# A change to a kernel

A Trainium2 kernel in raw Bass. Each change is traced through the code before it is run; then its result is given, and at the end why.

## The inputs

From the reference program:

~~~python
D_MODEL = 1024
BATCH = 1
SEQ = 1024
DEPTH = 2
DEC_BATCH = 8
DEC_SEQ = 1
PAST_LEN = 256
PAGE_SIZE = 128
N_MIXERS = 2
N_A_LAYERS = (DEPTH + 1) // 2
N_B_LAYERS = DEPTH // 2
WINDOWS = (128, 512, 2048)
DILATIONS = (1, 4, 16)
N_GROUPS = 3
A_HEADS = 8
A_HEAD_DIM = 64
A_BLOCK = 128
R_HEADS = 4
R_QK_DIM = D_MODEL // R_HEADS
R_V_DIM = 2 * R_QK_DIM
R_CHUNK = 128
FFN_HIDDEN = ((8 * D_MODEL + 3 * 256 - 1) // (3 * 256)) * 256
ROPE_THETA = 10000.0
EPS = 1e-6
kernel_name = "dilated_window_retention_hybrid_step"
_drawn_inputs = setup_inputs
def setup_inputs(seed: int = 0) -> dict:
    key = jax.random.key(seed)
    ks = jax.random.split(key, 24)
    f32 = jnp.float32
    def nrm(k, shape, scale):
        return scale * jax.random.normal(k, shape, f32)
    a_width = A_HEADS * A_HEAD_DIM
    r_in = R_HEADS * (2 * R_QK_DIM + 2 * R_V_DIM)
    return {
        "x_prompt": nrm(ks[0], (BATCH, SEQ, D_MODEL), 1.0),
        "x_sample": nrm(ks[1], (DEC_BATCH, DEC_SEQ, D_MODEL), 1.0),
        "cache_kv_g0": nrm(ks[2], (N_A_LAYERS, DEC_BATCH, min(WINDOWS[0], PAST_LEN), 2, A_HEADS, A_HEAD_DIM), 1.0),
        "cache_kv_g1": nrm(ks[3], (N_A_LAYERS, DEC_BATCH, min(WINDOWS[1], PAST_LEN), 2, A_HEADS, A_HEAD_DIM), 1.0),
        "cache_kv_g2": nrm(ks[4], (N_A_LAYERS, DEC_BATCH, min(WINDOWS[2], PAST_LEN), 2, A_HEADS, A_HEAD_DIM), 1.0),
        "state_retention": nrm(ks[5], (N_B_LAYERS, DEC_BATCH, R_HEADS, R_QK_DIM, R_V_DIM), 1.0),
        "mix_norm": 1.0 + nrm(ks[6], (DEPTH, D_MODEL), 0.1),
        "ffn_norm": 1.0 + nrm(ks[7], (DEPTH, D_MODEL), 0.1),
        "a_w_qkv": nrm(ks[8], (N_A_LAYERS, D_MODEL, N_GROUPS * 3 * a_width), D_MODEL ** -0.5),
        "a_q_norm": 1.0 + nrm(ks[9], (N_A_LAYERS, N_GROUPS, A_HEAD_DIM), 0.1),
        "a_k_norm": 1.0 + nrm(ks[10], (N_A_LAYERS, N_GROUPS, A_HEAD_DIM), 0.1),
        "a_w_o": nrm(ks[11], (N_A_LAYERS, a_width, D_MODEL), a_width ** -0.5),
        "r_w_in": nrm(ks[12], (N_B_LAYERS, D_MODEL, r_in), D_MODEL ** -0.5),
        "r_out_norm": 1.0 + nrm(ks[13], (N_B_LAYERS, R_HEADS, R_V_DIM), 0.1),
        "r_w_o": nrm(ks[14], (N_B_LAYERS, R_HEADS * R_V_DIM, D_MODEL), (R_HEADS * R_V_DIM) ** -0.5),
        "f_w_gate": nrm(ks[15], (DEPTH, D_MODEL, FFN_HIDDEN), D_MODEL ** -0.5),
        "f_w_up": nrm(ks[16], (DEPTH, D_MODEL, FFN_HIDDEN), D_MODEL ** -0.5),
        "f_w_down": nrm(ks[17], (DEPTH, FFN_HIDDEN, D_MODEL), FFN_HIDDEN ** -0.5),
    }
def setup_inputs(seed=0):
    import zlib
    import numpy as np
    out = dict(_drawn_inputs(seed))
    spreads = {}
    factors = {'a_q_norm': 2.956}
    for name, (base, spread) in spreads.items():
        noise = np.random.default_rng([zlib.crc32(name.encode()), seed]).standard_normal(out[name].shape)
        drawn = base * np.exp(spread * noise) if base else spread * noise
        out[name] = __import__('jax').numpy.asarray(drawn.astype(out[name].dtype))
    for name, factor in factors.items():
        out[name] = (out[name] * factor).astype(out[name].dtype)
    return out
~~~

## The kernel

This version passes the check below. Parts that the changes do not touch are left out, as marked.

~~~python
from contextlib import ExitStack
import concourse.bass as bass
from concourse import mybir
F32 = mybir.dt.float32
F32R = mybir.dt.float32r
ALU = mybir.AluOpType
ACT = mybir.ActivationFunctionType
AX = mybir.AxisListType
P = 128
D = 1024
KC = D // P
NS, NP = 8, 1024
T = NS + NP
TG = 3
TS = T // TG
MT = 1 + NP // P
UW = 2048
HC = UW // KC
G, H, DH = 3, 8, 64
AW = H * DH
RH, RQ, RV = 4, 256, 512
FF = 2816
FG = FF // HC
EPS = 1e-6
NB = 6
SLOTS = 3
CS = 3
RS = 4
QKV_J, WO_J, FFN_J, R1_J, RO_J = 6 * MT, 8 * TG, 12 + 8 * TG, 12 + 2 * MT + 12, 8 * TG
J_QKV = 0
J_WO = J_QKV + G * QKV_J
J_FFN0 = J_WO + WO_J
J_R1 = J_FFN0 + FG * FFN_J
J_RO = J_R1 + RH * R1_J
J_FFN1 = J_RO + RH * RO_J
U_QKV = 0
U_WO = U_QKV + 6 * G
U_FFN0 = U_WO + 3
U_R1 = U_FFN0 + 3 * FG
U_RO = U_R1 + 6 * RH
U_FFN1 = U_RO + 3 * RH
# ... lines 42 to 51 left out
def free(j, i=0, per=0):
    return i * (per // NB) + (j // NB + 1)
def drain(j, i=0, per=0):
    return i * (per // NB) + (j // NB + 2)
def tile_columns(m):
    return 0 if m == 0 else NS + P * (m - 1)
def trunk(nc, x, w, c, kv_cache, state_in, y, kv_p, kv_s, ret_p, ret_s, scratch):
    qkv_dram, acc_dram, q_dram, k_dram, v_dram, g_dram = scratch
    ctx = ExitStack()
    def sb(name, shape, dt=F32, scope=None):
        return (scope or ctx).enter_context(nc.sbuf_tensor(name, shape, dt))
    def sem(name):
        return ctx.enter_context(nc.semaphore(name))
    xT = sb("xT", [P, KC, T])
# ... lines 66 to 68 left out
    gains = sb("gains", [P, 4, KC])
    small = sb("small", [P, 2])
    epsb = small[:, 0:1]
# ... lines 72 to 82 stand in the diff
    ropeS = sb("ropeS", [P, MT, DH], scope=B)
    qkg = sb("qkg", [P, 2 * G, DH], scope=B)
    junk = sb("junk", [P, 2, HC], scope=B)
    ss = sb("ss", [P, 2, 4], scope=B)
    rq = sb("rq", [P, 2, 4], scope=B)
# ... lines 88 to 90 left out
    qs = sb("qs", [P, 4, DH], scope=B)
    ot = sb("ot", [P, NB, HC], scope=B)
    B.close()
# ... lines 94 to 106 stand in the diff
    bS = sb("bS", [P, 2, NS, H], scope=A)
    bl = sb("bl", [NS * H, 4], scope=A)
    B = ExitStack()
# ... lines 110 to 128 left out
    bV = sb("bV", [P, NS, 2, AW], scope=B2)
    B2.close()
    B.close()
    B = ExitStack()
# ... lines 133 to 140 left out
    A = ExitStack()
# ... lines 142 to 169 left out
    ps = ctx.enter_context(nc.psum_tensor("ps", [P, 8, 512], F32))
# ... lines 171 to 173 left out
    job_done = sem("job_done")
    drained = [sem(f"drained{b}") for b in range(NB)]
    x_loaded = [sem(f"x_loaded{t}") for t in range(TG)]
# ... lines 177 to 191 stand in the diff
    q_turned, k_turned, aq_ready, ak_ready = (sem(n) for n in ("q_turned", "k_turned", "aq_ready", "ak_ready"))
# ... lines 193 to 195 left out
    cb_loaded = [sem(f"cb_loaded{b}") for b in range(CS)]
# ... lines 197 to 203 stand in the diff
    r_loaded = [sem(f"r_loaded{b}") for b in range(RS)]
    k_up, kd_ready, rs_done, sT_ready, qd_ready, ro_done, up_done, st_ready = (
        sem(n) for n in ("k_up", "kd_ready", "rs_done", "sT_ready", "qd_ready", "ro_done", "up_done", "st_ready"))
    rsq_half, rsq_added = sem("rsq_half"), sem("rsq_added")
    rsq_ready, rsum_done, rroot_ready, rstep, y_ready, y_hi, y_lo = (
        sem(n) for n in ("rsq_ready", "rsum_done", "rroot_ready", "rstep", "y_ready", "y_hi", "y_lo"))
# ... lines 210 to 214 left out
    zl_step, zr_ready, zo_ready, zo_turned, zy_step, zy_hi, zy_lo = (
# ... lines 216 to 222 stand in the diff
        if n == 0:
            eng.wait_ge(x_loaded[t], 16)
            return
        if n == 1 or n == 3:
            j = (J_WO + WO_J if n == 1 else J_RO + RH * RO_J) - 1
        else:
            j = J_FFN0 + FG * FFN_J - 1 - 8 * (TG - 1 - t)
        for jj in range(j - NB + 1, j + 1):
# ... lines 231 to 242 stand in the diff
                    .then_inc(raw_loaded[s], 16)
            first = U_RO // SLOTS + 1
            mixing = U_WO // SLOTS + 1
# ... lines 246 to 250 left out
            for b in range(NS):
                k = b % 2
                pool.wait_ge(b_loaded[k], 16 * 8 * (b // 2 + 1))
# ... lines 254 to 260 stand in the diff
                load(h, 0, first)
                load(h, 1, first)
                for ch in range(8):
                    pool.wait_ge(rsq_ready, h * 8 + (ch + 1))
                    pool.tensor_tensor(rsq[:, 0:2, :], rsq[:, 0:2, :], rsq[:, 2:4, :], ALU.add).then_inc(rsq_half, 1)
# ... lines 266 to 278 stand in the diff
                sp.dma_start(xT[:, :, tok(t)], x[:, :, tok(t)]).then_inc(x_loaded[t], 16)
            with sp.Fori(0, G) as g:
# ... lines 281 to 350 left out
            for m in range(NP // P):
# ... lines 352 to 354 left out
                             acc_dram[:, m * P:(m + 1) * P, :].rearrange("g p n -> p g n")).then_inc(cb_loaded[m % CS], 16)
# ... lines 356 to 362 stand in the diff
                n = kv_p[g].shape[0]
                for s in range(2):
                    sp.dma_start(kv_p[g][:, s, :], qkv_dram[g, 1 + s, T - n:T, :]).then_inc(copied, 16)
# ... lines 366 to 369 left out
            with sp.Fori(0, RH) as h:
# ... lines 371 to 378 left out
                for u in range(2):
                    for m in range(MT):
# ... lines 381 to 384 left out
                        sp.dma_start(v_dram[bass.ds(h, 1), tile_columns(m):tile_columns(m) + rows,
                                            u * HC:(u + 1) * HC].rearrange("a t n -> (a t) n"),
                                     rw[0:rows, n % 4, 0:HC]).then_inc(rstored[n % 4], 16)
                        n += 1
                for u in range(2):
# ... lines 390 to 396 stand in the diff
                            n += 1
            for b in range(4):
                sp.wait_ge(rstored[b], 16 * (RH * 36 // 4 + 1))
            sp.wait_ge(job_done, J_RO)
            sp.dma_start(eye8[:, :, :], c["eye8"]).then_inc(table_loaded, 16)
            with sp.Fori(0, RH) as h:
# ... lines 403 to 444 left out
                sp.sem_inc(sp_gate, 1)
                sp.dma_start(ret_p[head, :, :].rearrange("a (f p) n -> (a p) f n", p=P), state[:, :, :]).then_inc(state_stored, 16)
            for t in range(TG):
# ... lines 448 to 456 stand in the diff
        @block.scalar
        def _(act):
            def cut_hi(u, jobs, i=0, per_u=0, per_j=0):
                s = u % SLOTS
                act.wait_ge(raw_loaded[s], i * (16 * (per_u // SLOTS)) + 16 * (u // SLOTS + 1))
                if jobs:
# ... lines 463 to 503 stand in the diff
                    cut_hi(U_QKV + u + 2, u * MT, g, 6, QKV_J)
                    for m in range(MT):
                        jj = u * MT + m
                        b = jj % NB
                        act.wait_ge(job_done, g * QKV_J + (jj + 1))
                        if u < 4:
                            k = jj % 2
                            bank = ps[:, b, 0:HC].rearrange("p (h d) -> p h d", h=4)
                            for h in range(4):
                                act.activation(junk[:, k, h * DH:(h + 1) * DH], bank[:, h, :], ACT.Square,
                                               accum_out=ss[:, k, h:h + 1]).then_inc(head_sq, 1)
# ... lines 515 to 527 stand in the diff
                    act.wait_ge(s_done, 2 * f)
                act.activation(aq[:, :, :], ps[:, 0, :].rearrange("p (c t) -> p c t", c=4), ACT.Copy).then_inc(aq_ready, 1)
# ... lines 530 to 570 left out
            act.activation(oH[:, :, 0:NS], ps[:, 5, 0:4 * NS].rearrange("p (c t) -> p c t", c=4), ACT.Copy).then_inc(b_oh, 1)
# ... lines 572 to 613 stand in the diff
                def y_cut(ch):
# ... lines 615 to 644 left out
                for u in range(3):
                    cut_hi(U_RO + u + 2, J_RO + (0, 9, 18)[u], h, 3, RO_J)
# ... lines 647 to 676 stand in the diff
            def unit_ready(u, i=0, per=0):
                pe.wait_ge(lo_ready[u % SLOTS], hi_ready_at(u, i, per))
                return u % SLOTS
            def tokens_stationary(s, m, b):
# ... lines 681 to 689 stand in the diff
                    s = unit_ready(u0 + a, i, per_u)
                    for t in OUT_ORDER:
                        for dl in range(len(tiles)):
# ... lines 693 to 695 left out
                            wv = [[x_[:, s, (dl * 4 + k) * P:(dl * 4 + k + 1) * P] for x_ in (wH, wL)] for k in range(4)]
                            passes(ps[:, b, 0:TS], wv, [[x_[:, k, tok(t)] for x_ in (oh, ol)] for k in range(4)])\
# ... lines 698 to 712 stand in the diff
# ... lines 713 to 781 left out
            for m in range(NP // P):
# ... lines 783 to 785 left out
                for p in range(4):
                    mm = pe.transpose(ps[:, m % 2, p * P:(p + 1) * P], cp[:, p * P:(p + 1) * P], ident[:, :])
# ... lines 788 to 794 stand in the diff
            pe.wait_ge(b_diag, 1)
            for p in range(4):
                mm = pe.matmul(ps[:, 5, p * NS:(p + 1) * NS], bA[:, p * P:(p + 1) * P], bE[:, :], start=True, stop=True)
# ... lines 798 to 813 stand in the diff
                    for d in range(KC):
                        b = bank_free(j, i, FFN_J)
                        wv = [[x_[:, s, k * D + d * P:k * D + (d + 1) * P] for x_ in (wH, wL)] for k in range(2)]
# ... lines 817 to 826 stand in the diff
                    if u in (2, 3):
                        for m in range(MT):
                            tokens_stationary(s, m, bank_free(J_R1 + jj, h, R1_J)).then_inc(job_done, 1)
# ... lines 830 to 840 stand in the diff
                    pe.wait_ge(drained[q], free(J_RO + q, h, RO_J))
# ... lines 842 to 888 left out
                def before(n):
# ... lines 890 to 893 left out
                    if n == 3:
# ... lines 895 to 897 left out
                        for e in range(4):
                            mm = pe.transpose(ps[:, 6, e * NS:(e + 1) * NS], zo[:, e * P:(e + 1) * P], ident[0:NS, 0:NS])
                        mm.then_inc(zo_turned, 1)
# ... lines 901 to 908 stand in the diff
            tt, ts, stt = dve.tensor_tensor, dve.tensor_scalar, dve.scalar_tensor_tensor
            def cut_lo(u, i=0, per_u=0):
                s = u % SLOTS
# ... lines 912 to 940 stand in the diff
                dve.sem_inc(stored[b], 16)
            for b in range(4):
                dve.sem_inc(rstored[b], 16)
            for b in range(RS):
# ... lines 945 to 953 stand in the diff
                        continue
                    for m in range(MT):
# ... lines 956 to 961 stand in the diff
                        dve.wait_ge(rope_step, steps + 1)
                        for h, done in enumerate((rope_step, rope_step, rope_step, drained[b])):
# ... lines 964 to 969 left out
                        for a in range(2):
                            tt(qs[:, :, a * 32:(a + 1) * 32], qn[:, :, (1 - a) * 32:(2 - a) * 32],
                               ropeS[:, m:m + 1, a * 32:(a + 1) * 32].broadcast_to([P, 4, 32]), ALU.mult).then_inc(rope_step, 1)
# ... lines 973 to 978 stand in the diff
# ... lines 979 to 1090 left out
            def out_drain(u0, j0, i=0, per_u=0, per_j=0):
                j = j0
                for a, tiles in enumerate(OUT_TILES):
                    cut_lo(u0 + a + 2, i, per_u)
                    for t in OUT_ORDER:
                        for d in tiles:
                            dve.wait_ge(job_done, i * per_j + (j + 1))
                            tt(xT[:, d, tok(t)], ps[:, j % NB, 0:TS], xT[:, d, tok(t)], ALU.add).then_inc(drained[j % NB], 1)
# ... lines 1099 to 1119 stand in the diff
                        if t < 2 and d == 3 and not last:
                            cut_lo(u0 + 3 + t, i, 3)
# ... lines 1122 to 1137 stand in the diff
                        steps = h * (6 * 3) + 3 * n
                        dve.wait_ge(job_done, h * R1_J + (j1 + 2))
# ... lines 1140 to 1147 left out
                        dve.wait_ge(drained[b2], drain(j1 + 1, h, R1_J))
                        dve.wait_ge(drained[b1], drain(j1, h, R1_J))
# ... lines 1150 to 1157 stand in the diff
                def y_rest(ch):
# ... lines 1159 to 1210 left out
                tt(zy[:, 1, :, :], zy[:, 0, :, :], zg[:, :, :], ALU.mult).then_inc(zy_step, 1)
                dve.wait_ge(zy_hi, h + 1)
# ... lines 1213 to 1219 stand in the diff
def weight_units(a_w_qkv, a_w_o, r_w_in, r_w_o, f_w_gate, f_w_up, f_w_down):
# ... lines 1221 to 1239 left out
    for c0 in range(0, 3 * G * AW, HC):
# ... lines 1241 to 1244 left out
        for c0 in (h * RQ, D + h * RQ, 2 * D + h * RV, 2 * D + h * RV + HC, 4 * D + h * RV, 4 * D + h * RV + HC):
# ... lines 1246 to 1334 left out
~~~

## The check

Each version is built for the chip and then run in the instruction-level simulator with its race detector on. The run must end, and the outputs must be finite and agree with the reference within bounds. A version can fail by a data race, a semaphore race, a deadlock, NaN or inf, wrong values, a read of memory that it has not written, or a refusal by the build. The simulator fills memory that was never written with NaN and refuses most reads of bytes that still belong to an earlier tile. The race detector takes semaphore waits and drains, with what follows from them, as order. Queue order serves between TensorE's matmuls and transposes, except in the row-tile case below; on another engine it does not order a compute instruction's write after an earlier compute instruction's read, whatever the distance. It also counts as data races, when nothing orders them, two engines on one PSUM bank and 32-partition quadrant, reads included; two matmuls from different row tiles of one tiling mode into one bank and quadrant; and two Pool instructions in which different Q7 cores both read or both write the same 16 partitions, the cores being counted from each operand's start partition. A wait on an engine's compute instruction covers its earlier compute instructions. Most reads of SBUF or PSUM bytes last written under another tensor's name are refused, padding included.

## Change 1, to the kernel above

~~~diff
--- before.py
+++ after.py
@@ -72,11 +72,12 @@
     eps64 = small[:, 1:2]
     ones = sb("ones", [P, P])
     ident = sb("ident", [P, P])
+    tokn = sb("tokn", [P, 4, MT])
     A = ExitStack()
     hH = sb("hH", [P, KC, T], F32R, A)
     hL = sb("hL", [P, KC, T], F32R, A)
     sq = sb("sq", [P, 4, TS], scope=A)
-    un = sb("un", [P, 4, TS], scope=A)
+    acc = sb("acc", [P, T], scope=A)
     rt = sb("rt", [P, TG, TS], scope=A)
     B = ExitStack()
     ropeC = sb("ropeC", [P, MT, DH], scope=B)
@@ -94,13 +95,14 @@
     B = ExitStack()
     hidH = sb("hidH", [P, 2, T], F32R, B)
     hidL = sb("hidL", [P, 2, T], F32R, B)
-    gs = sb("gs", [P, 3, TS], scope=B)
-    us = sb("us", [P, 2, TS], scope=B)
+    gt = sb("gt", [P, 3, TS], scope=B)
+    ur = sb("ur", [P, 3, TS], scope=B)
     B.close()
     B = ExitStack()
     cosR = sb("cosR", [P, T], scope=B)
     sinR = sb("sinR", [P, T], scope=B)
     rw = sb("rw", [P, 4, 2 * TS], scope=B)
+    un = sb("un", [P, 4, TS], scope=B)
     B.close()
     A.close()
     A = ExitStack()
@@ -177,15 +179,18 @@
     const_loaded = sem("const_loaded")
     table_loaded = sem("table_loaded")
     ones_set = sem("ones_set")
-    table_ready = sem("table_ready")
+    gains_loaded = sem("gains_loaded")
     sq_ready, sq_used, sum_done = sem("sq_ready"), sem("sq_used"), sem("sum_done")
     root_ready, recip_ready = sem("root_ready"), sem("recip_ready")
-    normed, h_hi, h_lo = sem("normed"), sem("h_hi"), sem("h_lo")
+    h_hi, h_lo = sem("h_hi"), sem("h_lo")
+    ms_done, e_ready, tok_root, tok_ready = sem("ms_done"), sem("e_ready"), sem("tok_root"), sem("tok_ready")
     head_sq, root_q = sem("head_sq"), sem("root_q")
     rope_step, rope_done = sem("rope_step"), sem("rope_done")
     stored = [sem(f"stored{b}") for b in range(NB)]
+    gs_ready, us_ready = sem("gs_ready"), sem("us_ready")
     hid_hi, hid_ready = sem("hid_hi"), sem("hid_ready")
     rrope_step, rrope_done = sem("rrope_step"), sem("rrope_done")
+    turned_scaled, gate_ready = sem("turned_scaled"), sem("gate_ready")
     rstored = [sem(f"rstored{b}") for b in range(4)]
     aqk_loaded = [sem(f"aqk_loaded{b}") for b in range(QS)]
     av_loaded = [sem(f"av_loaded{b}") for b in range(QS)]
@@ -197,7 +202,7 @@
     c_max, c_step, cm_done, cw_exp, co_ready, co_turned, o_hi, o_lo = (sem(n) for n in ("c_max", "c_step", "cm_done", "cw_exp", "co_ready", "co_turned", "o_hi", "o_lo"))
     b_loaded = [sem(f"b_loaded{b}") for b in range(2)]
     b_prod, b_red = sem("b_prod"), sem("b_red")
-    bv_loaded = [sem(f"bv_loaded{b}") for b in range(NS)]
+    bv_loaded = [sem(f"bv_loaded{b}") for b in range(NS // 2)]
     b_scored, b_turned, b_step, b_exp, b_pturned, b_masked, b_pv, b_diag, b_out, b_oh, b_ol = (
         sem(n) for n in ("b_scored", "b_turned", "b_step", "b_exp", "b_pturned", "b_masked", "b_pv",
                          "b_diag", "b_out", "b_oh", "b_ol"))
@@ -216,7 +221,6 @@
         sem(n) for n in ("zl_step", "zr_ready", "zo_ready", "zo_turned", "zy_step", "zy_hi", "zy_lo"))
     state_stored = sem("state_stored")
     copied = sem("copied")
-    y_stored = sem("y_stored")
     def hi_ready_at(u, i=0, per=0):
         return i * (per // SLOTS) + (u // SLOTS + 1)
     def norm_x_wait(eng, n, t):
@@ -231,12 +235,28 @@
             eng.wait_ge(drained[jj % NB], drain(jj))
     def tok(t):
         return slice(t * TS, (t + 1) * TS)
+    def sum_index(n, t):
+        return (n - 1) * TG + t
+    def sum_bank(n, t):
+        return 6 + sum_index(n, t) % 2
     with nc.Block() as block:
         @block.gpsimd
         def _(pool):
             for s in range(SLOTS):
-                pool.wait_ge(x_loaded[min(s, 1)], 16)
+                if s:
+                    pool.wait_ge(x_loaded[s - 1], 16)
                 pool.dma_start(raw[:, s, :], w[s]).then_inc(raw_loaded[s], 16)
+            def square_sums(n):
+                for t in range(TG):
+                    for k in range(1, KC):
+                        a = (n * TG + t) * KC + k
+                        pool.wait_ge(sq_ready, a + 1)
+                        if k == 1:
+                            pool.tensor_tensor(acc[:, tok(t)], sq[:, (a - 1) % 4, :], sq[:, a % 4, :], ALU.add).then_inc(sq_used, 2)
+                        else:
+                            pool.wait_ge(sq_used, a)
+                            pool.tensor_tensor(acc[:, tok(t)], acc[:, tok(t)], sq[:, a % 4, :], ALU.add).then_inc(sq_used, 1)
+            square_sums(0)
             def load(r, s, before=0):
                 pool.wait_ge(lo_ready[s], r + before)
                 pool.dma_start(raw[:, s, :], w[bass.ds(r * SLOTS + (before * SLOTS + s), 1)].rearrange("a p n -> (a p) n"))\
@@ -254,7 +274,16 @@
                 for tl, n in ((0, P), (1, 83)):
                     pool.tensor_tensor(bK[0:n, k, tl, :], bK[0:n, k, tl, :], bQ[0:n, k, tl, :], ALU.mult).then_inc(b_prod, 1)
             load(mixing, 2)
-            with pool.Fori(mixing + 1, first) as r:
+            square_sums(1)
+            second = U_R1 // SLOTS + 1
+            with pool.Fori(mixing + 1, second) as r:
+                for s in range(SLOTS):
+                    load(r, s)
+            load(second, 0)
+            load(second, 1)
+            square_sums(2)
+            load(second, 2)
+            with pool.Fori(second + 1, first) as r:
                 for s in range(SLOTS):
                     load(r, s)
             with pool.Fori(0, RH) as h:
@@ -266,13 +295,15 @@
                     pool.wait_ge(rsq_half, h * 8 + (ch + 1))
                     pool.tensor_tensor(rsq[:, 0, :], rsq[:, 0, :], rsq[:, 1, :], ALU.add).then_inc(rsq_added, 1)
                 load(h, 2, first)
+            square_sums(3)
             with pool.Fori(first + RH, UNITS // SLOTS) as r:
                 for s in range(SLOTS):
                     load(r, s)
         @block.sync
         def _(sp):
             sp.dma_start(xT[:, :, tok(0)], x[:, :, tok(0)]).then_inc(x_loaded[0], 16)
-            for dst, src in ((gains[:, :, :], c["gains"]), (small[:, :], c["small"]), (ident[:, :], c["ident"]),
+            sp.dma_start(gains[:, :, :], c["gains"]).then_inc(gains_loaded, 16)
+            for dst, src in ((small[:, :], c["small"]), (ident[:, :], c["ident"]),
                              (ropeC[:, :, :], c["ropeC"]), (ropeS[:, :, :], c["ropeS"]), (qkg[:, :, :], c["qkg"])):
                 sp.dma_start(dst, src).then_inc(const_loaded, 16)
             for t in range(1, TG):
@@ -356,7 +387,7 @@
                 if m >= 1:
                     for b in (range(2) if m == 1 else range(m, m + 1)):
                         for part, tl, src in cache_rows(b, 1):
-                            sp.dma_start(bV[part, b, tl, :], src).then_inc(bv_loaded[b], 16)
+                            sp.dma_start(bV[part, b, tl, :], src).then_inc(bv_loaded[b // 2], 16)
             for g in range(G):
                 sp.dma_start(kv_s[g][:, 0:kv_s[g].shape[1] - 1, :], kv_cache[g][:, 1:, :]).then_inc(copied, 16)
             for g in range(G):
@@ -390,7 +421,7 @@
                     for t in range(TG):
                         for f in range(2):
                             jj = 12 + 2 * MT + u * 6 + t * 2 + f
-                            sp.wait_ge(drained[jj % NB], drain(J_R1 + jj, h, R1_J))
+                            sp.wait_ge(gate_ready, h * 12 + (u * 6 + t * 2 + f + 1))
                             sp.sem_inc(sp_gate, 1)
                             sp.dma_start(g_dram[bass.ds(h, 1), :, 2 * u + f, tok(t)].rearrange("a p t -> (a p) t"),
                                          rw[:, n % 4, 0:TS]).then_inc(rstored[n % 4], 16)
@@ -448,9 +479,8 @@
                 last = J_FFN1 + FG * FFN_J - KC * (TG - 1 - t)
                 for jj in range(last - NB, last):
                     sp.wait_ge(drained[jj % NB], drain(jj))
-                sp.dma_start(y[:, :, tok(t)], xT[:, :, tok(t)]).then_inc(y_stored, 16)
-            sp.wait_ge(y_stored, 16 * TG)
-            sp.wait_ge(copied, 16 * (G + 4 * G))
+                sp.dma_start(y[:, :, tok(t)], xT[:, :, tok(t)]).then_inc(copied, 16)
+            sp.wait_ge(copied, 16 * (G + 4 * G + TG))
             sp.wait_ge(state_stored, 16 * (RH + 1))
             for k in range(RS):
                 sp.wait_ge(z_stored[k], 16 * (RH * NS // RS + 1))
@@ -463,41 +493,25 @@
                     act.wait_ge(job_done, i * per_j + jobs)
                 act.activation(wH[:, s, :], raw[:, s, :], ACT.Copy).then_inc(hi_ready[s], 1)
             def norm(n):
-                def squares(t, ks):
-                    if ks[0] == 0:
-                        norm_x_wait(act, n, t)
-                    for k in ks:
+                for t in range(TG):
+                    norm_x_wait(act, n, t)
+                    if n == 0 and t == 0:
+                        act.wait_ge(gains_loaded, 16)
+                    for k in range(KC):
+                        act.activation(hH[:, k, tok(t)], xT[:, k, tok(t)], ACT.Copy, scale=gains[:, n, k:k + 1]).then_inc(h_hi, 1)
+                    if n == 0 and t < 2:
+                        cut_hi(t, 0)
+                    for k in range(KC):
                         a = (n * TG + t) * KC + k
                         if a >= 4:
                             act.wait_ge(sq_used, a - 3)
                         act.activation(sq[:, a % 4, :], xT[:, k, tok(t)], ACT.Square).then_inc(sq_ready, 1)
-                def root(t):
-                    b = 6 + (n * TG + t) % 2
-                    if n == 0:
-                        act.wait_ge(const_loaded, 96)
-                    else:
-                        act.wait_ge(table_ready, n)
-                    act.wait_ge(sum_done, n * TG + t + 1)
-                    act.activation(rt[:, t, :], ps[:, b, 0:TS], ACT.Sqrt, bias=epsb, scale=1.0 / D).then_inc(root_ready, 1)
-                if n:
-                    act.wait_ge(root_ready, n * TG)
-                    act.activation(rt[:, 0, 0:1], small[:, 0:1], ACT.Sqrt).then_inc(table_ready, 1)
-                squares(0, range(KC))
-                for t in range(TG):
-                    if t + 1 < TG:
-                        squares(t + 1, range(2))
-                    root(t)
-                    if t + 1 < TG:
-                        squares(t + 1, range(2, KC))
-                    if n == 0 and t < 2:
-                        cut_hi(t, 0)
-                for t in range(1, TG):
-                    for k in range(KC):
-                        a = (n * TG + t) * KC + k
-                        act.wait_ge(normed, a + 1)
-                        act.activation(hH[:, k, tok(t)], un[:, a % 4, :], ACT.Copy).then_inc(h_hi, 1)
+            def root(n, t):
+                act.wait_ge(sum_done, sum_index(n, t) + 1)
+                act.activation(rt[:, t, :], ps[:, sum_bank(n, t), 0:TS], ACT.Sqrt, bias=epsb, scale=1.0 / D).then_inc(root_ready, 1)
             norm(0)
-            with act.Fori(0, G) as g:
+            act.wait_ge(const_loaded, 80)
+            def qkv_group(g, first):
                 for u in range(6):
                     if u == 0:
                         act.wait_ge(drained[NB - 1], free(NB - 1, g, QKV_J))
@@ -515,13 +529,22 @@
                             act.wait_ge(head_sq, g * (16 * MT) + 4 * (jj + 1))
                             if jj >= 2:
                                 act.wait_ge(rope_done, g * (4 * MT) + (jj - 1))
+                            if first and u == 0 and m % 3 == 0:
+                                act.wait_ge(e_ready, 2 * (m // 3 + 1))
                             if u < 2:
-                                act.activation(rq[:, k, :], ss[:, k, :], ACT.Sqrt, bias=eps64, scale=1.0).then_inc(root_q, 1)
+                                act.activation(rq[:, k, :], ss[:, k, :], ACT.Sqrt, bias=tokn[:, 1, m:m + 1], scale=1.0).then_inc(root_q, 1)
                             else:
-                                act.activation(rq[:, k, :], ss[:, k, :], ACT.Sqrt, bias=epsb, scale=1.0 / DH).then_inc(root_q, 1)
+                                act.activation(rq[:, k, :], ss[:, k, :], ACT.Sqrt, bias=tokn[:, 0, m:m + 1], scale=1.0 / DH).then_inc(root_q, 1)
                         else:
                             act.wait_ge(stored[b], g * (16 * (QKV_J // NB)) + 16 * (jj // NB + 1))
-                            act.activation(ot[:, b, :], ps[:, b, 0:HC], ACT.Copy).then_inc(drained[b], 1)
+                            act.activation(ot[:, b, :], ps[:, b, 0:HC], ACT.Copy, scale=tokn[:, 2, m:m + 1]).then_inc(drained[b], 1)
+                    if first and u == 0:
+                        act.activation(tokn[:, 3, :], tokn[:, 0, :], ACT.Sqrt, scale=1.0 / EPS).then_inc(tok_root, 1)
+                    if first and u == 3:
+                        act.wait_ge(tok_ready, 1)
+            qkv_group(0, True)
+            with act.Fori(1, G) as g:
+                qkv_group(g, False)
             def queries(f):
                 act.wait_ge(q_turned, f + 1)
                 if f:
@@ -572,42 +595,55 @@
             for u in range(3):
                 cut_hi(U_WO + u + 2, J_WO + (0, 9, 18)[u])
             norm(1)
-            def ffn_turn(i, j0, u0, last=False):
+            def ffn_turn(i, j0, u0, n=None, last=False):
                 cut_hi(u0 + 2, j0, i, 3, FFN_J)
+                h0 = 6 * FG * (j0 == J_FFN1)
                 for p in range(6):
-                    jg, ju = j0 + 2 * p, j0 + 2 * p + 1
-                    act.wait_ge(job_done, i * FFN_J + (jg + 1))
-                    act.wait_ge(drained[ju % NB], free(ju, i, FFN_J))
-                    act.activation(gs[:, p % 3, :], ps[:, jg % NB, 0:TS], ACT.Silu).then_inc(drained[jg % NB], 1)
+                    jg = j0 + 2 * p
+                    if n and p % 2 == 0:
+                        root(n, p // 2)
+                    act.wait_ge(drained[jg % NB], drain(jg, i, FFN_J))
+                    act.activation(gt[:, p % 3, :], gt[:, p % 3, :], ACT.Silu).then_inc(gs_ready, 1)
                 if not last:
                     cut_hi(u0 + 3, j0 + 12, i, 3, FFN_J)
                     cut_hi(u0 + 4, j0 + 12, i, 3, FFN_J)
-            with act.Fori(0, FG) as i:
+            ffn_turn(0, J_FFN0, U_FFN0, 1)
+            with act.Fori(1, FG) as i:
                 ffn_turn(i, J_FFN0, U_FFN0)
             norm(2)
-            act.wait_ge(const_loaded, 96)
-            with act.Fori(0, RH) as h:
+            def r1_head(h, first):
                 def unit_cut(u):
                     cut_hi(U_R1 + u + 2, J_R1 + (0, 6, 12, 12 + MT, 12 + 2 * MT, 18 + 2 * MT)[u], h, 6, R1_J)
                 unit_cut(0)
+                if first:
+                    for t in range(TG):
+                        root(2, t)
+                    act.wait_ge(ms_done, 4)
+                    act.activation(tokn[:, 3, :], ps[:, 6, 0:2 * MT].rearrange("p (m a) -> p m a", a=2)[:, :, 0], ACT.Sqrt, bias=epsb,
+                                   scale=1.0 / D).then_inc(tok_root, 1)
                 unit_cut(1)
                 n = 6
                 for u in range(2):
                     unit_cut(2 + u)
                     for m in range(MT):
                         jj = 12 + u * MT + m
+                        if first and u == 0 and m == 0:
+                            act.wait_ge(tok_ready, 2)
                         act.wait_ge(job_done, h * R1_J + (J_R1 + jj + 1))
                         act.wait_ge(rstored[n % 4], h * (16 * 9) + 16 * (n // 4 + 1))
-                        act.activation(rw[:, n % 4, 0:HC], ps[:, jj % NB, 0:HC], ACT.Copy).then_inc(drained[jj % NB], 1)
+                        act.activation(rw[:, n % 4, 0:HC], ps[:, jj % NB, 0:HC], ACT.Copy, scale=tokn[:, 2, m:m + 1])\
+                            .then_inc(drained[jj % NB], 1)
                         n += 1
                 for u in range(2):
                     unit_cut(4 + u)
                     for q in range(6):
                         jj = 12 + 2 * MT + u * 6 + q
-                        act.wait_ge(job_done, h * R1_J + (J_R1 + jj + 1))
-                        act.wait_ge(rstored[n % 4], h * (16 * 9) + 16 * (n // 4 + 1))
-                        act.activation(rw[:, n % 4, 0:TS], ps[:, jj % NB, 0:TS], ACT.Silu).then_inc(drained[jj % NB], 1)
+                        act.wait_ge(drained[jj % NB], drain(J_R1 + jj, h, R1_J))
+                        act.activation(rw[:, n % 4, 0:TS], rw[:, n % 4, 0:TS], ACT.Silu).then_inc(gate_ready, 1)
                         n += 1
+            r1_head(0, True)
+            with act.Fori(1, RH) as h:
+                r1_head(h, False)
             act.wait_ge(table_loaded, 16 * 8)
             with act.Fori(0, RH) as h:
                 act.wait_ge(head_loaded, h * 64 + 64)
@@ -647,30 +683,32 @@
             for k in range(RS):
                 act.wait_ge(z_stored[k], 16 * (RH * NS // RS + 1))
             act.wait_ge(state_stored, 16 * (RH + 1))
+            act.wait_ge(zy_lo, RH + 1)
             norm(3)
-            with act.Fori(0, FG - 1) as i:
+            ffn_turn(0, J_FFN1, U_FFN1, 3)
+            with act.Fori(1, FG - 1) as i:
                 ffn_turn(i, J_FFN1, U_FFN1)
             ffn_turn(FG - 1, J_FFN1, U_FFN1, last=True)
         @block.tensor
         def _(pe):
-            def norm(n):
-                for t in range(TG):
-                    b = 6 + (n * TG + t) % 2
-                    if n * TG + t >= 2:
-                        pe.wait_ge(root_ready, n * TG + t - 1)
-                    for k in range(KC):
-                        pe.wait_ge(sq_ready, (n * TG + t) * KC + k + 1)
-                        mm = pe.matmul(ps[:, b, 0:TS], ones[:, :], sq[:, ((n * TG + t) * KC + k) % 4, :],
-                                       start=(k == 0), stop=(k == KC - 1))
-                        mm.then_inc(sq_used, 1)
-                    pe.wait_ge(sq_used, (n * TG + t + 1) * KC)
-                    pe.sem_inc(sum_done, 1)
+            def sums(n, t):
+                if sum_index(n, t) >= 2:
+                    pe.wait_ge(root_ready, sum_index(n, t) - 1)
+                pe.wait_ge(sq_used, (n * TG + t + 1) * KC)
+                pe.matmul(ps[:, sum_bank(n, t), 0:TS], ones[:, :], acc[:, tok(t)], start=True, stop=True).then_inc(sum_done, 1)
+            def token_sums(ms, b):
+                for m in ms:
+                    c0 = tile_columns(m)
+                    mm = pe.matmul(ps[:, b, 2 * m:2 * m + 2], acc[:, c0:c0 + P], ones[:, 0:2], start=True, stop=True)
+                mm.then_inc(ms_done, 1)
             def bank_free(j, i=0, per=0):
                 pe.wait_ge(drained[j % NB], free(j, i, per))
                 return j % NB
-            def passes(out, lhs, rhs):
+            def passes(out, lhs, rhs, base=None):
                 n = len(lhs)
                 for k in range(n):
+                    if base is not None:
+                        pe.wait_ge(h_lo, base + k + 1)
                     for q, (a, b) in enumerate(((0, 0), (0, 1), (1, 0))):
                         mm = pe.matmul(out, lhs[k][a], rhs[k][b], start=(k == 0 and q == 0), stop=(k == n - 1 and q == 2))
                 return mm
@@ -681,9 +719,9 @@
                 c0 = tile_columns(m)
                 wv = [[x_[:, s, :].rearrange("p (k n) -> p k n", k=KC)[:, k, :] for x_ in (wH, wL)] for k in range(KC)]
                 return passes(ps[:, b, 0:HC], [[x_[:, k, c0:c0 + P] for x_ in (hH, hL)] for k in range(KC)], wv)
-            def tokens_moving(s, f, t, b):
+            def tokens_moving(s, f, t, b, base=None):
                 wv = [[x_[:, s, :].rearrange("p (k n) -> p k n", k=KC)[:, k, f * P:(f + 1) * P] for x_ in (wH, wL)] for k in range(KC)]
-                return passes(ps[:, b, 0:TS], wv, [[x_[:, k, tok(t)] for x_ in (hH, hL)] for k in range(KC)])
+                return passes(ps[:, b, 0:TS], wv, [[x_[:, k, tok(t)] for x_ in (hH, hL)] for k in range(KC)], base)
             def out_projection(u0, j0, oh, ol, i=0, per_u=0, per_j=0, before=None):
                 j = j0
                 for a, tiles in enumerate(OUT_TILES):
@@ -698,15 +736,23 @@
                                 .then_inc(job_done, 1)
                             j += 1
             pe.wait_ge(ones_set, 1)
-            norm(0)
-            with pe.Fori(0, G) as g:
+            def qkv_group(g, first):
                 for u in range(6):
                     s = unit_ready(u, g, 6)
                     for m in range(MT):
-                        if u == 0:
+                        if first and u == 0:
                             pe.wait_ge(h_lo, ((tile_columns(m) + P - 1) // TS + 1) * KC)
                         b = bank_free(u * MT + m, g, QKV_J)
                         tokens_stationary(s, m, b).then_inc(job_done, 1)
+                        if first and u == 0 and m in (4, 7, 8):
+                            t = (4, 7, 8).index(m)
+                            pe.wait_ge(sq_used, (t + 1) * KC)
+                            if t == 2:
+                                pe.wait_ge(e_ready, 2)
+                            token_sums(range(3 * t, 3 * t + 3), 6 + t % 2)
+            qkv_group(0, True)
+            with pe.Fori(1, G) as g:
+                qkv_group(g, False)
             def turn(f):
                 k = f % QS
                 pe.wait_ge(aqk_loaded[k], 32 * sum(AT_PIECES[k:f + 1:QS]))
@@ -788,7 +834,7 @@
                 mm.then_inc(co_turned, 1)
                 if m == 0:
                     pe.wait_ge(b_masked, 2)
-                pe.wait_ge(bv_loaded[m], 16 * 4)
+                pe.wait_ge(bv_loaded[m // 2], 16 * 8)
                 pe.matmul(ps[0:64, 2, :], bT[:, 0, m, :], bV[:, m, 0, :], start=(m == 0), stop=False)
                 mm = pe.matmul(ps[0:64, 2, :], bT[0:83, 1, m, :], bV[0:83, m, 1, :], start=False, stop=(m == NS - 1))
             mm.then_inc(b_pv, 1)
@@ -798,16 +844,17 @@
             mm.then_inc(b_out, 1)
             pe.wait_ge(b_ol, 1)
             out_projection(U_WO, J_WO, oH, oL)
-            norm(1)
-            def ffn_turn(i, j0, u0):
+            def ffn_turn(i, j0, u0, n=None):
                 s0, s1 = unit_ready(u0, i, 3), unit_ready(u0 + 1, i, 3)
                 j = j0
                 for t in range(TG):
-                    pe.wait_ge(h_lo, ((2 if j0 == J_FFN0 else 4) * TG - (TG - 1 - t)) * KC)
                     for f in range(2):
                         for s in (s0, s1):
-                            tokens_moving(s, f, t, bank_free(j, i, FFN_J)).then_inc(job_done, 1)
+                            tokens_moving(s, f, t, bank_free(j, i, FFN_J), (n * TG + t) * KC if n and f == 0 and s == s0 else None)\
+                                .then_inc(job_done, 1)
                             j += 1
+                    if n:
+                        sums(n, t)
                 s = unit_ready(u0 + 2, i, 3)
                 for t in range(TG):
                     pe.wait_ge(hid_ready, i * 6 + (6 * FG * (j0 == J_FFN1) + 2 * t + 2))
@@ -817,10 +864,10 @@
                         passes(ps[:, b, 0:TS], wv, [[x_[:, k, tok(t)] for x_ in (hidH, hidL)] for k in range(2)])\
                             .then_inc(job_done, 1)
                         j += 1
-            with pe.Fori(0, FG) as i:
+            ffn_turn(0, J_FFN0, U_FFN0, 1)
+            with pe.Fori(1, FG) as i:
                 ffn_turn(i, J_FFN0, U_FFN0)
-            norm(2)
-            with pe.Fori(0, RH) as h:
+            def r1_head(h, first):
                 jj = 0
                 for u in range(6):
                     s = unit_ready(U_R1 + u, h, 6)
@@ -830,11 +877,18 @@
                             jj += 1
                     else:
                         for t in range(TG):
-                            if u == 0:
-                                pe.wait_ge(h_lo, (3 * TG - (TG - 1 - t)) * KC)
                             for f in range(2):
-                                tokens_moving(s, f, t, bank_free(J_R1 + jj, h, R1_J)).then_inc(job_done, 1)
+                                tokens_moving(s, f, t, bank_free(J_R1 + jj, h, R1_J),
+                                              (2 * TG + t) * KC if first and u == 0 and f == 0 else None).then_inc(job_done, 1)
                                 jj += 1
+                                if first and jj in (4, 6, 8):
+                                    sums(2, (4, 6, 8).index(jj))
+                    if first and u == 1:
+                        pe.wait_ge(root_ready, sum_index(2, TG - 1) + 1)
+                        token_sums(range(MT), 6)
+            r1_head(0, True)
+            with pe.Fori(1, RH) as h:
+                r1_head(h, False)
             pe.wait_ge(table_loaded, 16 * 8)
             with pe.Fori(0, RH) as h:
                 for q in range(NB):
@@ -901,8 +955,8 @@
                     if n == 6:
                         pe.wait_ge(zy_lo, h + 2)
                 out_projection(U_RO, J_RO, yH, yL, h, 3, RO_J, before)
-            norm(3)
-            with pe.Fori(0, FG) as i:
+            ffn_turn(0, J_FFN1, U_FFN1, 3)
+            with pe.Fori(1, FG) as i:
                 ffn_turn(i, J_FFN1, U_FFN1)
         @block.vector
         def _(dve):
@@ -912,29 +966,18 @@
                 dve.wait_ge(hi_ready[s], hi_ready_at(u, i, per_u))
                 tt(wL[:, s, :], raw[:, s, :], wH[:, s, :], ALU.subtract).then_inc(lo_ready[s], 1)
             def norm(n):
-                def low(a):
-                    k, t = a % KC, a // KC % TG
-                    dve.wait_ge(h_hi, a + 1)
-                    tt(hL[:, k, tok(t)], un[:, a % 4, :], hH[:, k, tok(t)], ALU.subtract).then_inc(h_lo, 1)
                 for t in range(TG):
-                    dve.wait_ge(root_ready, n * TG + t + 1)
-                    dve.reciprocal(rt[:, t, :], rt[:, t, :]).then_inc(recip_ready, 1)
-                    dve.wait_ge(recip_ready, n * TG + t + 1)
                     for k in range(KC):
                         a = (n * TG + t) * KC + k
-                        if a >= 4:
-                            dve.wait_ge(h_lo, a - 3)
-                        stt(out=un[:, a % 4, :], in0=xT[:, k, tok(t)], scalar=gains[:, n, k:k + 1], in1=rt[:, t, :],
-                            op0=ALU.mult, op1=ALU.mult).then_inc(normed, 1)
-                        if t == 0:
-                            dve.wait_ge(normed, a + 1)
-                            dve.tensor_copy(hH[:, k, tok(t)], un[:, a % 4, :]).then_inc(h_hi, 1)
-                        if k >= 2:
-                            low(a - 2)
-                    low(a - 1)
-                    low(a)
+                        dve.wait_ge(h_hi, a + 1)
+                        stt(out=hL[:, k, tok(t)], in0=xT[:, k, tok(t)], scalar=gains[:, n, k:k + 1], in1=hH[:, k, tok(t)],
+                            op0=ALU.mult, op1=ALU.subtract).then_inc(h_lo, 1)
                     if n == 0 and t < 2:
                         cut_lo(t)
+            def recip(n, t):
+                dve.wait_ge(root_ready, sum_index(n, t) + 1)
+                dve.reciprocal(rt[:, t, :], rt[:, t, :]).then_inc(recip_ready, 1)
+                dve.wait_ge(recip_ready, sum_index(n, t) + 1)
             dve.memset(ones[:, :], 1.0).then_inc(ones_set, 1)
             for b in range(NB):
                 dve.sem_inc(drained[b], 1)
@@ -945,9 +988,10 @@
                 dve.sem_inc(z_stored[b], 16)
             for s_, n_ in ((acc_stored[0], 16), (acc_stored[1], 16), (y_lo, RS), (zy_lo, 1), (z_read, RS), (kd_ready, 1), (sT_ready, 1), (rrope_done, 1), (zo_ready, 1), (state_stored, 16)):
                 dve.sem_inc(s_, n_)
-            dve.wait_ge(const_loaded, 96)
+            dve.wait_ge(gains_loaded, 16)
             norm(0)
-            with dve.Fori(0, G) as g:
+            dve.wait_ge(const_loaded, 80)
+            def qkv_group(g, first):
                 for u in range(6):
                     cut_lo(u + 2, g, 6)
                     if u >= 4:
@@ -956,6 +1000,14 @@
                         jj = u * MT + m
                         b, k = jj % NB, jj % 2
                         steps = g * (7 * 4 * MT) + 7 * jj
+                        if first and u == 0 and m % 3 == 0:
+                            dve.wait_ge(ms_done, m // 3 + 1)
+                            means = ps[:, 6 + m // 3 % 2, 2 * m:2 * m + 6].rearrange("p (m a) -> p m a", a=2)[:, :, 0]
+                            for row, times in ((0, 1.0), (1, 64.0)):
+                                ts(tokn[:, row, m:m + 3], means, times * EPS / D, times * EPS * EPS, ALU.mult, ALU.add).then_inc(e_ready, 1)
+                        if first and u == 1 and m == 0:
+                            dve.wait_ge(tok_root, 1)
+                            dve.reciprocal(tokn[:, 2, :], tokn[:, 3, :]).then_inc(tok_ready, 1)
                         bank = ps[:, b, 0:HC].rearrange("p (h d) -> p h d", h=4)
                         dve.wait_ge(root_q, g * (4 * MT) + (jj + 1))
                         dve.reciprocal(ri[:, k, :], rq[:, k, :]).then_inc(rope_step, 1)
@@ -973,6 +1025,9 @@
                         dve.wait_ge(rope_step, steps + 7)
                         dve.wait_ge(stored[b], g * (16 * (QKV_J // NB)) + 16 * (jj // NB + 1))
                         tt(ot[:, b, :].rearrange("p (h d) -> p h d", h=4), qc[:, :, :], qs[:, :, :], ALU.add).then_inc(rope_done, 1)
+            qkv_group(0, True)
+            with dve.Fori(1, G) as g:
+                qkv_group(g, False)
             def keys(f):
                 dve.wait_ge(k_turned, f + 1)
                 dve.tensor_copy(ak[:, f % 2, :, :], ps[:, 1, :].rearrange("p (c t) -> p c t", c=4)).then_inc(ak_ready, 1)
@@ -1099,21 +1154,32 @@
                             j += 1
             out_drain(U_WO, J_WO)
             norm(1)
-            def ffn_turn(i, j0, u0, last=False):
+            def ffn_turn(i, j0, u0, n=None, last=False):
                 cut_lo(u0 + 2, i, 3)
                 h0 = 6 * FG * (j0 == J_FFN1)
+                def hidden(p):
+                    t, f = p // 2, p % 2
+                    dve.wait_ge(gs_ready, i * 6 + (h0 + p + 1))
+                    tt(ur[:, p % 3, :], ur[:, p % 3, :], gt[:, p % 3, :], ALU.mult).then_inc(us_ready, 1)
+                    dve.wait_ge(us_ready, i * 6 + (h0 + p + 1))
+                    dve.tensor_copy(hidH[:, f, tok(t)], ur[:, p % 3, :]).then_inc(hid_hi, 1)
+                    dve.wait_ge(hid_hi, i * 6 + (h0 + p + 1))
+                    tt(hidL[:, f, tok(t)], ur[:, p % 3, :], hidH[:, f, tok(t)], ALU.subtract).then_inc(hid_ready, 1)
                 for p in range(6):
                     jg, ju = j0 + 2 * p, j0 + 2 * p + 1
-                    t, f = p // 2, p % 2
-                    dve.wait_ge(drained[jg % NB], drain(jg, i, FFN_J))
+                    t = p // 2
+                    if n and p % 2 == 0:
+                        recip(n, t)
+                    dve.wait_ge(job_done, i * FFN_J + (jg + 1))
+                    if p >= 3:
+                        dve.wait_ge(hid_ready, i * 6 + (h0 + p - 2))
+                    tt(gt[:, p % 3, :], ps[:, jg % NB, 0:TS], rt[:, t, :], ALU.mult).then_inc(drained[jg % NB], 1)
                     dve.wait_ge(job_done, i * FFN_J + (ju + 1))
-                    if p >= 2:
-                        dve.wait_ge(hid_ready, i * 6 + (h0 + p - 1))
-                    tt(us[:, p % 2, :], ps[:, ju % NB, 0:TS], gs[:, p % 3, :], ALU.mult).then_inc(drained[ju % NB], 1)
-                    dve.wait_ge(drained[ju % NB], drain(ju, i, FFN_J))
-                    dve.tensor_copy(hidH[:, f, tok(t)], us[:, p % 2, :]).then_inc(hid_hi, 1)
-                    dve.wait_ge(hid_hi, i * 6 + (h0 + p + 1))
-                    tt(hidL[:, f, tok(t)], us[:, p % 2, :], hidH[:, f, tok(t)], ALU.subtract).then_inc(hid_ready, 1)
+                    tt(ur[:, p % 3, :], ps[:, ju % NB, 0:TS], rt[:, t, :], ALU.mult).then_inc(drained[ju % NB], 1)
+                    if p:
+                        hidden(p - 1)
+                dve.wait_ge(drained[ju % NB], drain(ju, i, FFN_J))
+                hidden(5)
                 j = j0 + 12
                 for t in range(TG):
                     for d in range(KC):
@@ -1122,16 +1188,21 @@
                         dve.wait_ge(job_done, i * FFN_J + (j + 1))
                         tt(xT[:, d, tok(t)], ps[:, j % NB, 0:TS], xT[:, d, tok(t)], ALU.add).then_inc(drained[j % NB], 1)
                         j += 1
-            with dve.Fori(0, FG) as i:
+            ffn_turn(0, J_FFN0, U_FFN0, 1)
+            with dve.Fori(1, FG) as i:
                 ffn_turn(i, J_FFN0, U_FFN0)
             norm(2)
-            dve.wait_ge(table_loaded, 16 * 7)
-            dve.wait_ge(h_lo, 3 * TG * KC)
-            with dve.Fori(0, RH) as h:
+            def r1_head(h, first):
                 n = 0
                 for u, scale in ((0, 1.0), (1, RQ ** -0.5)):
                     cut_lo(U_R1 + u + 2, h, 6)
                     for t in range(TG):
+                        if first and u == 0:
+                            recip(2, t)
+                            dve.wait_ge(table_loaded, 16 * 7)
+                            tt(cosR[:, tok(t)], cosR[:, tok(t)], rt[:, t, :], ALU.mult).then_inc(turned_scaled, 1)
+                            tt(sinR[:, tok(t)], sinR[:, tok(t)], rt[:, t, :], ALU.mult).then_inc(turned_scaled, 1)
+                            dve.wait_ge(turned_scaled, 2 * t + 2)
                         j1 = J_R1 + u * 6 + 2 * t
                         b1, b2 = j1 % NB, (j1 + 1) % NB
                         x1, x2 = ps[:, b1, 0:TS], ps[:, b2, 0:TS]
@@ -1150,8 +1221,22 @@
                         dve.wait_ge(rrope_step, steps + 3)
                         tt(rw[:, n % 4, TS:2 * TS], un[:, 2, :], un[:, 3, :], ALU.add).then_inc(rrope_done, 1)
                         n += 1
+                if first:
+                    dve.wait_ge(tok_root, 2)
+                    dve.reciprocal(tokn[:, 2, :], tokn[:, 3, :]).then_inc(tok_ready, 1)
                 for u in range(2, 6):
                     cut_lo(U_R1 + u + 2, h, 6)
+                    if u < 4:
+                        continue
+                    for q in range(6):
+                        jj = 12 + 2 * MT + (u - 4) * 6 + q
+                        n = 6 + 2 * MT + (u - 4) * 6 + q
+                        dve.wait_ge(job_done, h * R1_J + (J_R1 + jj + 1))
+                        dve.wait_ge(rstored[n % 4], h * (16 * 9) + 16 * (n // 4 + 1))
+                        tt(rw[:, n % 4, 0:TS], ps[:, jj % NB, 0:TS], rt[:, q // 2, :], ALU.mult).then_inc(drained[jj % NB], 1)
+            r1_head(0, True)
+            with dve.Fori(1, RH) as h:
+                r1_head(h, False)
             dve.wait_ge(table_loaded, 16 * 8)
             with dve.Fori(0, RH) as h:
                 dve.wait_ge(head_loaded, h * 64 + 64)
@@ -1213,7 +1298,8 @@
                 tt(yL[:, :, 0:NS], zy[:, 1, :, :], yH[:, :, 0:NS], ALU.subtract).then_inc(zy_lo, 1)
                 out_drain(U_RO, J_RO, h, 3, RO_J)
             norm(3)
-            with dve.Fori(0, FG - 1) as i:
+            ffn_turn(0, J_FFN1, U_FFN1, 3)
+            with dve.Fori(1, FG - 1) as i:
                 ffn_turn(i, J_FFN1, U_FFN1)
             ffn_turn(FG - 1, J_FFN1, U_FFN1, last=True)
     ctx.close()
~~~

### Trace

1. Hunks in order.
- Tensors: `tokn` [P,4,9] added. `acc` [P,1032] takes the place of `un` in A, and `un` moves to the third B scope. `gs`, `us` become `gt`, `ur`, three slots each.
- Semaphores: `gains_loaded`, `ms_done`, `e_ready`, `tok_root`, `tok_ready`, `gs_ready`, `us_ready`, `turned_scaled`, `gate_ready` added. `table_ready`, `normed`, `y_stored` removed. `bv_loaded` goes from 8 to 4.
- Pool: `square_sums(0..3)` added, and the loads around round `second` split.
- Sync: `gains` gets its own semaphore, and `bv_loaded[b // 2]`, `gate_ready` and `copied` for y are used.
- Scalar: unnormalised `hH`, `root`, `tokn` biases and scales, in-place Silu, first trips peeled.
- Tensor: `sums`, `token_sums` on banks 6 and 7, and per-k `h_lo` waits.
- Vector: `hL` by `stt`, `recip`, pipelined `hidden`, scaled cosR and sinR, and gate drains.

2. Space. Lines 66 to 68 are left out; they are taken as `raw`, `wH`, `wL`, each 3*2048*4 = 24576 bytes.
- Persistent: 33024 + 73728 + 128 + 8 + 512 + 512 + 144 = 108056.
- A: 66048 + 5504 + 4128 + 4128 = 79808.
- Hidden B: 8256*2 + 4128*2 = 24768. Third B: 4128*2 + 11008 + 5504 = 24768.
- Sum: 212632 against about 212,800 usable. About 200 bytes remain. It fits. The other A scopes grow by only 144 bytes; their lists are left out.

3. Squares. Does a ring slot get overwritten early? At k=1 Pool adds 2, so `sq_used` = base+2; after each later k it is a+1. The accumulate at k=2 waits `sq_used >= a`, which is exactly the previous total. Scalar at a=4 waits 1, met by the first +2 after sq 0 and 1 are read. At a=95 it waits 92, which is the read of 91. Closed. Pool operands are all SBUF from partition 0.

4. Token sums for n=0. Tiles 0..2 end at column 264 (<344), tiles 3..5 at 648 (<688), tiles 6..8 at 1032, so the `sq_used` waits 8, 16, 24 cover them. Can the banks deadlock?
- `ms_done` 1 follows job 4, and job 6 needs job 0 drained, which needs only that value.
- `ms_done` 2 follows job 7, which needs job 1 drained. `ms_done` 3 follows job 8, which needs job 2.
- Bank 6 is rewritten only after `e_ready >= 2`, both reads of the first triple.

No cycle.

5. Values. With r = 1/sqrt(ms+EPS), head norm of r*q equals q over sqrt(mean(q²) + EPS*(ms+EPS)). `times * EPS / D` and `times * EPS * EPS` give that, with 64 for the queries. `tokn[:,3]` = sqrt(tokn0/EPS) = sqrt(ms+EPS), and its reciprocal scales V. Scalar has seen `e_ready` 6 before it, and waits `tok_ready` before u=4. The FFN gives silu(g*r)*(u*r). Rotary tables times rt give the scaled q and k. All agree.

6. Removed waits and reused memory.
- `hH` is written by Scalar after `norm_x_wait`, whose drains follow the last jobs and so every PE read of the old tile. `hL` follows `h_hi`.
- For n=3 the added `zy_lo`, with `z_stored` and `state_stored`, precedes the writes.
- Pool's `acc` writes follow `sq_ready`, hence those same waits.
- `un` in the third B overlays `gt` and `ur`; Vector's `recip_ready` wait stands between.
- Constants: 5 DMAs give 80. `gains` is waited separately by Scalar and Vector.

7. Loads. U_R1=54, so `second`=19. `load(19,0)` and `load(19,1)` need the low halves of units 54 and 55, cut in the last FFN0 turn. `load(19,2)` needs unit 56, cut after norm(2), and it stands after `square_sums(2)`. Round 7 slot 2 needs unit 20, cut in the output projection. Round 30 slot 2 needs unit 89, cut in the last head. No cycle.

8. `sums` banks. Index 0..8 alternates 6, 7; index i waits `root_ready >= i-1`, the root that read the same bank.
- FFN: `sums(1,0)` follows jobs 0..3. Jobs 6 and 7 need Vector's drains of 0 and 1, which need root 0. Fine.
- R1: sums fall at jj 4, 6, 8, and job 6 needs root(2,0), already possible. `token_sums` waits `root_ready >= 6`, so bank 6 (index 4) has been read. Vector's wait on `tok_root` 2 comes after its rope drains. PE does not need `tok_ready` before its first V jobs. Fine.

9. Gate path. `rw` slot at n=24 waits `rstored[0] >= 16*7`. Vector drains, Scalar waits `drained`, applies Silu in place, and sync waits `gate_ready` h*12+index: 1 first, 48 last. Increments of `drained` by Scalar (job 24) and Vector (job 30) are chained by `bank_free`. Closed.

10. `gt` and `ur` reuse. At p=3 the wait is `hid_ready` 1, the end of hidden(0), which read slot 0. Across turns, Vector's down-job waits imply `hid_ready` 6. For FFN1 the counts start at h0=66. The writes after reads are ordered.

11. Read after write on `ur`. hidden(0) runs at p=1 and waits `gs_ready` 1. That covers gt(0), whose drain Scalar waited, but not the `ur(0)` write issued after it. `job_done` 3 and 4 do not cover it either. Is it exposed? Two Vector instructions, gt(1) and ur(1), stand between. The Trainium skill's Vector page reports a stale same-engine read with nothing between and says one intervening Vector op removes it. The stated detector rule denies queue order to a write after a read at any distance; it does not plainly deny this case. hidden(5), with nothing between, has its own wait on `drained[ju % NB]`. The adjacent case is guarded and the distant one relies on distance. This stays the main risk.

12. `bv_loaded`. Two b's with four DMAs each give 128, which is `16 * 8`. PE at m=2 needs b=3, loaded in sync's m=3 trip, whose cb slot was used at m=0. At m=6 it needs b=7, with slot 1 used at m=4. The wait lines 352 to 354 are left out, but a three-slot ring suffices. `copied` gains TG DMAs, and the final wait gains TG.

13. Weighing. Counts, banks, space and algebra close. The riskiest new access is the in-place read of `ur[:, p % 3, :]`, held by the two full-size Vector instructions between for p<5 and by the `drained` wait for p=5. If the detector demands a semaphore there, the failure would be a data race. The forecast is a pass, with that doubt.

Verdict before the run: it passes the check (chance of passing: 69 in 100).

### Result

The version failed with a data race.

~~~text
RaceCondition: Single-core race (core 0)
READ(ur) without proper synchronization with prior op WRITE(ur) which is DVE instruction #1494, but this READ is only synchronized with DVE instructions through #1493.
Prior Instruction I-16368 : DVE TensorTensor wait:S[job_done]>=188 out=[dt.float32@ur_set:[[1032, 128], [1, 344]]] in=[dt.float32@ps_set+512:[[4096, 128], [1, 344]], dt.float32@rt_set:[[1032, 128], [1, 344]]] op=AluOpType.mult  update:S[drained1]++1
Current Instruction I-16374 : DVE TensorTensor wait:S[gs_ready]>=1 out=[dt.float32@ur_set:[[1032, 128], [1, 344]]] in=[dt.float32@ur_set:[[1032, 128], [1, 344]], dt.float32@gt_set:[[1032, 128], [1, 344]]] op=AluOpType.mult  update:S[us_ready]++1
~~~

## Trying a fix

Step 11 found it: I-16368 is `ur(0)`, job 187 (`job_done` 188, `drained1`), write #1494; I-16374 is the product in `hidden(0)`. `gs_ready` 1 covers only `gt(0)`, through #1493. Each `hidden(p)`, not only the last, needs its own `ur` drain wait.

~~~diff
--- before.py
+++ after.py
@@ -1161,4 +1161,5 @@
                     t, f = p // 2, p % 2
                     dve.wait_ge(gs_ready, i * 6 + (h0 + p + 1))
+                    dve.wait_ge(drained[(j0 + 2 * p + 1) % NB], drain(j0 + 2 * p + 1, i, FFN_J))
                     tt(ur[:, p % 3, :], ur[:, p % 3, :], gt[:, p % 3, :], ALU.mult).then_inc(us_ready, 1)
                     dve.wait_ge(us_ready, i * 6 + (h0 + p + 1))
~~~

The new wait counts the drain that the `ur` write of the same p increments, already issued when `hidden(p)` runs, so it cannot deadlock. For job 187 it asks `drained1` for 33. The next increment of that bank comes at p+3, after the wait. It covers p = 0 to 4 in every turn of both FFNs; for p = 5 it repeats the existing wait. No space changes. A second fault in the retention or gate path may still be hidden, which is the main doubt. Chance of passing: 77 in 100.

The patched version passed the check.

The pass confirms the missing completion wait; the patched version was not run on a chip. The patch cures the fault and gives up no part of the change. "Each `hidden(p)`" is too wide: from p = 1 on, the `us_ready` wait of the preceding call already covers `ur(p)`, so those waits add no order. "The next increment of that bank comes at p+3" is false from p = 3 on, where a down job gives it.

## Why change 1 failed

The check's statement decides: waits and drains count as order, and between compute instructions queue order by itself serves only TensorE's matmuls and transposes, except in the row-tile case. The message applies it to a Vector read after write. Before the change, a `drained[ju % NB]` wait stood between each `us` write and its `tensor_copy`.

For a chip, the Trainium skill's Vector page measured other operand forms, and it reports AWS's compiler wanting a semaphore. The page also measured that one intervening Vector op removes the stale read, and gt(1) and ur(1) stand between here. By that measurement a chip would probably read the right values, but an observed distance is not a guarantee.

The trace in hindsight. Step 11 found the exposed pair, then went wrong in the weighing: "it does not plainly deny this case". The detector's rule is a positive list, and a Vector read after write with no covering wait or drain is outside it. The sentence on writes after reads was taken as the full extent of the refusal.

A chip measurement about an intervening op was allowed to stand in for the detector's rule. Step 13 repeated this with "held by the two full-size Vector instructions between", which is not order in the check.

Step 11 was also wrong that `hidden(5)` has "nothing between": `hidden(4)`, with its three Vector instructions, stands between the write of ur(5) and that read. Its `us_ready` wait is on an instruction issued after ur(5), so it already covers that write. In the same way, for p from 1 to 4 the `us_ready` wait in `hidden(p - 1)` covers ur(p). Step 13's "for p<5" is therefore wrong too: only p = 0 of each turn lacked a covering wait, and the patched version supplies it there.

The printed diff showed the gap: the per-pair `drained[ju % NB]` wait was removed and survived only before `hidden(5)`.

To carry over. When a Vector step is pipelined and its consumer is delayed, check that each delayed read has a wait or a drain that covers its own producer, and not merely the instruction ahead of it. A wait on the producer or on any later compute instruction of its engine serves. For this detector, intervening Vector instructions do not count as order.
